# A change to a kernel

A Trainium2 kernel in raw Bass. Each change is traced through the code before it is run; then its result is given, and at the end why.

## The inputs

From the reference program:

~~~python
D_MODEL = 1024
BATCH = 1
SEQ = 256
DEPTH = 2
N_EVEN = (DEPTH + 1) // 2
N_ODD = DEPTH // 2
D_FF = 2816
NORM_EPS = 1e-6
ATTN_HEADS = 8
HEAD_DIM = 64
ATTN_WIDTH = ATTN_HEADS * HEAD_DIM
ROT_DIM = HEAD_DIM // 4
ROPE_THETA = 500000.0
MOBA_BLOCK = 256
MOBA_TOPK = 3
MOBA_Q_CHUNK = 32
LRU_WIDTH = 512
LRU_HEADS = 8
LRU_HEAD_DIM = LRU_WIDTH // LRU_HEADS
LRU_CONV = 4
LRU_C = 8.0
AB_IN = 3 * ATTN_WIDTH + 2 * LRU_WIDTH
AB_OUT = ATTN_WIDTH + LRU_WIDTH
SC_WIDTH = D_MODEL
SC_CONV = 3
D_MIX = D_MODEL
S5_WIDTH = D_MIX // 2
S5_GROUP_CH = 16
S5_GROUPS = S5_WIDTH // S5_GROUP_CH
S5_STATE = 64
S5_CHUNK = 128
GLA_WIDTH = D_MIX - S5_WIDTH
GLA_HEADS = 4
GLA_DK = GLA_WIDTH // 2
GLA_HEAD_K = GLA_DK // GLA_HEADS
GLA_HEAD_V = GLA_WIDTH // GLA_HEADS
GLA_GATE_RANK = 16
GLA_GATE_TAU = 16.0
GLA_CHUNK = 64
IN_SPLITS = (S5_WIDTH, S5_WIDTH + GLA_DK, S5_WIDTH + 2 * GLA_DK, S5_WIDTH + 2 * GLA_DK + GLA_WIDTH, S5_WIDTH + 2 * GLA_DK + 2 * GLA_WIDTH)
N_EXPERTS = 8
def setup_inputs(seed=0):
    out = dict(first_inputs(seed))
    for name, value in second_inputs(seed + 1).items():
        if name != "x":
            out[name + "_2"] = value
    return out
def setup_inputs(seed=0):
    import zlib
    import numpy as np
    out = dict(_drawn_inputs(seed))
    spreads = {}
    factors = {'lru_gate_a_b': 7.186,
     'lru_gate_x_b': 7.593,
     'mod_b_2': 3.749,
     's5_lam_re_2': 64.0,
     's5_lam_im_2': 29.344,
     's5_log_dt_2': 32.472,
     's5_b_re_2': 33.512,
     's5_b_im_2': 43.824,
     's5_c_re_2': 46.816,
     's5_c_im_2': 40.544,
     's5_b_glu_2': 51.32,
     'gla_b_alpha_2': 8.0,
     'gla_head_gain_2': 5.431,
     'moe_b_router_2': 4.804,
     'ln_ffn_b_2': 3.464}
    for name, (base, spread) in spreads.items():
        noise = np.random.default_rng([zlib.crc32(name.encode()), seed]).standard_normal(out[name].shape)
        drawn = base * np.exp(spread * noise) if base else spread * noise
        out[name] = jnp.asarray(drawn.astype(out[name].dtype))
    for name, factor in factors.items():
        out[name] = (out[name] * factor).astype(out[name].dtype)
    return out
~~~

## The kernel

This version passes the check below. Parts that the changes do not touch are left out, as marked.

~~~python
from contextlib import ExitStack
import numpy as np
import concourse.bass as bass
from concourse import mybir
F32 = mybir.dt.float32
F32R = mybir.dt.float32r
I32 = mybir.dt.int32
ALU = mybir.AluOpType
ACT = mybir.ActivationFunctionType
AX = mybir.AxisListType
P = 128
S = 256
NT = S // P
D = 1024
KD = D // P
# ... lines 16 to 19 left out
NE = 8
BLK = 1024
EPS = 1e-6
# ... lines 23 to 27 left out
SUBS = [("ffn", NF1), ("ab", 10), ("ffn", NF1), ("ffn", NF1), ("c", 11), ("ffn", NF1),
        ("mix2", 10), ("ffn", NF2), ("mix2", 10), ("moe", NE * NF2)]
START = [0]
# ... lines 31 to 34 left out
for kind, n in SUBS:
    FSTART.append(FSTART[-1] + (n if kind in ("ffn", "moe") else 0))
COLS = {}
# ... lines 38 to 44 stand in the diff
CONST = {}
_at = 0
for name, n in [("ident", P), ("amask", 3 * P), ("cos", S), ("sin", S), ("rot", P),
# ... lines 48 to 50 left out
NCONST = _at
class Chain:
    def __init__(self, eng, sem):
        self.eng, self.sem, self.n, self.reg = eng, sem, 0, 0
    def link(self, ins):
        self.n += 1
        ins.then_inc(self.sem, 1)
        self.eng.wait_ge(self.sem, self.reg + self.n)
def ge(eng, sm, n, dyn=0):
# ... lines 60 to 63 left out
def program(nc, A, out):
    with ExitStack() as ctx:
        def sb(name, shape, dt=F32):
            return ctx.enter_context(nc.sbuf_tensor(name, shape, dt))
        def sem(name):
            return ctx.enter_context(nc.semaphore(name))
# ... lines 70 to 75 left out
        X = sb("residual", [P, NT, D])
        XH, XL = sb("xT_hi", [P, KD, S], F32R), sb("xT_lo", [P, KD, S], F32R)
        MH, ML = sb("mixT_hi", [P, KD, S], F32R), sb("mixT_lo", [P, KD, S], F32R)
        ROW = sb("rows", [P, 3 * D])
        cst = sb("const", [P, NCONST])
        col = sb("cols", [P, NCOL])
        HH = [sb(f"h_hi{i}", [P, S], F32R) for i in range(2)]
        HL = [sb(f"h_lo{i}", [P, S], F32R) for i in range(2)]
        modT = sb("modT", [P, 96])
        small = sb("small", [P, 264])
# ... lines 86 to 89 left out
        scr = sb("scratch", [P, 16384])
        PA = ctx.enter_context(nc.psum_tensor("acc", [P, 4, 512], F32))
        PB = ctx.enter_context(nc.psum_tensor("work", [P, 4, 512], F32))
        def C(name, i=0, n=1):
            return col[:, COLS[name][0] + i:COLS[name][0] + i + n]
# ... lines 95 to 101 stand in the diff
        smax, nmax, ssum, srec = (small[:, 48 + 4 * i:52 + 4 * i] for i in range(4))
        gss, grs = small[:, 64:72], small[:, 72:80]
        rt = [small[:, 80 + 16 * i:96 + 16 * i].rearrange("p (t e) -> p t e", t=NT) for i in range(8)]
        rt1 = [small[:, 208 + 2 * i:210 + 2 * i] for i in range(6)]
        def view(at, n):
            return scr[:, at:at + n]
        XN = view(0, 2048).rearrange("p (t d) -> p t d", t=NT)
        XTF = view(2048, 2048).rearrange("p (k s) -> p k s", k=KD)
        TMP = view(2048, 2048).rearrange("p (t d) -> p t d", t=NT)
        SG = [view(4096 + 256 * i, 256) for i in range(2)]
        HF = [view(4608 + 256 * i, 256) for i in range(2)]
        ACC = view(5120, 2048).rearrange("p (t d) -> p t d", t=NT)
# ... lines 114 to 120 stand in the diff
        LG, VA = view(3088, 1024), view(4112, 1024).rearrange("p (t d) -> p t d", t=NT)
        PR = [view(5136 + 384 * i, 384) for i in range(2)]
# ... lines 123 to 160 left out
        XGF = view(2048, 1024)
        XGH, XGL = ([x[:, 4 * i:4 * i + 4, :].rearrange("p a (b s) -> p (a b) s", b=2) for i in range(2)]
# ... lines 163 to 169 stand in the diff
        gu_landed = [sem(f"gu_landed{i}") for i in range(2)]
        d_landed = [sem(f"d_landed{i}") for i in range(2)]
        gu_hi, d_hi, gu_lo, d_lo = sem("gu_hi"), sem("d_hi"), sem("gu_lo"), sem("d_lo")
        gu_used, d_used = sem("gu_used"), sem("d_used")
        dve_step, pool_step = sem("dve_step"), sem("pool_step")
        small_ready, c_act_done = sem("small_ready"), sem("c_act_done")
        par_exp, par_angle, par_trig, par_ready = (sem("par_" + n) for n in ("exp", "angle", "trig", "ready"))
        mod_in = [sem(f"mod_in{i}") for i in range(3)]
        mod_term, mod_sums, mod_cols, mod_copied = (sem("mod_" + n) for n in ("term", "sums", "cols", "copied"))
# ... lines 179 to 184 stand in the diff
        gt_ps = sem("gt_ps")
        a = {n: sem("ab_" + n) for n in (
            "v_sb", "rot", "roped", "scores", "masked", "nmax", "exp", "probs", "pT", "pT_sb", "av",
            "conv", "gates", "sig", "la", "ea", "neg", "root", "rec", "gelu")}
        c_x, c_y = sem("c_x_copied"), sem("c_y")
        g = {n: sem("gla_" + n) for n in (
            "vg_sb", "z", "zabs", "zexp", "diff", "exp", "qks", "scores", "masked", "o", "sq",
            "root", "gout", "og", "oT")}
        s = {n: sem("s5_" + n) for n in (
            "table", "c_ready", "bu", "bu_used", "states", "prod", "prod2", "y", "ysum", "gelu", "yh", "yl", "sig", "gated")}
        logits, route_d, route_e, out_done = (sem(n) for n in ("logits", "route_d", "route_e", "out_done"))
        gu_landed4 = [gu_landed[N0 % 2], gu_landed[(N0 + 1) % 2], sem("gu_landed2"), sem("gu_landed3")]
# ... lines 197 to 199 left out
        moe_s = {n: sem("moe_" + n) for n in (
            "chosen", "ranks", "routed", "onehots", "gathered", "wT", "xg_f", "xg_h", "xg_l", "y", "scattered",
            "acc", "wT_sb", "hf", "hT", "hh")}
# ... lines 203 to 210 left out
        MOD_AT = [0, 2, 3, 7]
        MOD_START = [START[b] for b in MOD_AT]
        SECOND = 6
        def tile2(x):
# ... lines 215 to 233 stand in the diff
                load(3, j * 2)
            if N0 % 2:
                load(N0 - 1)
            def load_moe_gu(i, dyn=0):
                k, n = i % 4, N0 + i
                if i < 2:
                    sp.wait_ge(gu_lo, n - 1)
                elif i < 4:
                    sp.wait_ge(s["ysum"], 8)
                else:
                    ge(sp, gu_lo, n - 3, dyn)
                sp.dma_start(RAW_GU[k] if k > 1 else RAW_GU[k][:, :], A["w_gu"][dyn + n]).then_inc(gu_landed4[k], 16)
            def load_moe_d(i, dyn=0):
# ... lines 247 to 251 left out
                sp.dma_start(RAW_D[k] if k > 1 else RAW_D[k][:, :], A["w_d"][dyn + n]).then_inc(d_landed4[k], 16)
# ... lines 253 to 260 left out
                    load_moe_d(i - LATER, j * 4)
            for i in range(NE * NF2, NE * NF2 + 3):
# ... lines 263 to 271 stand in the diff
                k = n % 2
                act.wait_ge(gu_landed[k], dyn * 8 + 16 * (n // 2 + 1))
                ge(act, gu_used, n - 1, dyn)
                act.activation(wh_gu[k][:, :, :, :].rearrange("p a k n -> p (a k n)"), raw_gu[k][:, :],
                               ACT.Copy).then_inc(gu_hi, 1)
            def hi_d(n, dyn=0):
                k = n % 2
                act.wait_ge(d_landed[k], dyn * 8 + 16 * (n // 2 + 1))
                ge(act, d_used, n - 1, dyn)
                act.activation(wh_d[k][:, :], raw_d[k][:, :], ACT.Copy).then_inc(d_hi, 1)
            def hi(n, dyn=0):
                hi_gu(n, dyn)
                hi_d(n, dyn)
            sums = [0]
            def squares(t, src, bias=None):
                ge(act, sq_done, sums[0])
# ... lines 288 to 296 stand in the diff
                    act.wait_ge(small_ready, 1)
                else:
                    act.wait_ge(act_table, tables[0])
                act.activation(small[:, 5:6], ones, f).then_inc(act_table, 1)
                tables[0] += 1
# ... lines 302 to 341 stand in the diff
                        hi_gu(n + 1, at)
                        ge(act, gu_used, n + 1, at)
                        act.activation(SG[n % 2], PB[:, n % 2, 0:S], ACT.Silu).then_inc(silu_done, 1)
                        hi_d(n + 1, at)
# ... lines 346 to 349 left out
            def mix_hi(dst, src):
                act.activation(dst, src, ACT.Copy).then_inc(mix_h, 1)
            def parameters():
                act.activation(s5p[:, 0, :], C("ldt", 0, 32), ACT.Exp).then_inc(par_exp, 1)
# ... lines 354 to 361 left out
            def ab(b):
# ... lines 363 to 367 left out
                def exps(h):
                    act.wait_ge(a["nmax"], h + 1)
                    for q, (at, n) in enumerate(((0, P), (P, S))):
                        m = 2 * (h % 2) + q
                        act.activation(PR[h % 2][:, at:at + n], PR[h % 2][:, at:at + n], ACT.Exp,
                                       bias=nmax[:, m:m + 1], accum_out=ssum[:, m:m + 1]).then_inc(a["exp"], 1)
# ... lines 374 to 468 left out
            def moe(b):
# ... lines 470 to 473 left out
                def step(i, at, width):
                    n = N0 + i
                    act.wait_ge(gu_used, at + (n + 1))
                    act.activation(SG[n % 2][:, 0:width], PB[:, n % 2, 0:width], ACT.Silu).then_inc(silu_done, 1)
                    if i < NF2 - 1:
                        moe_hi_gu(i + 2, at)
                        moe_hi_d(i, at)
                    else:
                        moe_hi_d(i, at)
                        moe_hi_gu(i + 2, at)
                def steps(e, width):
# ... lines 485 to 489 left out
                with act.Fori(0, NE // 2) as pair:
                    for r in range(2):
                        e = pair * 2 + r
                        count = act.value_load(members[:, bass.ds(e, 1)], min_val=0, max_val=S)
                        with act.If(count <= P):
                            steps(e, P)
                            gathered(r + 1, pair * 2)
                            act.wait_ge(d_used, e * NF2 + (N0 + NF2))
                            act.activation(YS, tile2(PA[:, 0:2, :]), ACT.Copy).then_inc(moe_s["y"], 1)
# ... lines 499 to 506 stand in the diff
                    ffn(START[b], 0, nf)
                elif kind == "ab":
# ... lines 509 to 517 left out
        def _(dve):
            chain = Chain(dve, dve_step)
            link = chain.link
            TT, TS, STT = dve.tensor_tensor, dve.tensor_scalar, dve.scalar_tensor_tensor
            def lo_gu(n, dyn=0):
                k = n % 2
                ge(dve, gu_hi, n + 1, dyn)
                wh, wl = (w[k][:, :, :, :].rearrange("p a k n -> p (a k n)") for w in (wh_gu, wl_gu))
                TT(wl, raw_gu[k][:, :], wh.bitcast(F32), ALU.subtract).then_inc(gu_lo, 1)
            def lo_d(n, dyn=0):
                k = n % 2
                ge(dve, d_hi, n + 1, dyn)
                TT(wl_d[k][:, :], raw_d[k][:, :], wh_d[k][:, :].bitcast(F32), ALU.subtract).then_inc(d_lo, 1)
            def lo(n, dyn=0):
                lo_gu(n, dyn)
                lo_d(n, dyn)
            def parameters():
                def q(i):
                    return s5p[:, i, :]
                re, im = C("re", 0, 32), C("im", 0, 32)
# ... lines 538 to 576 left out
                TS(lru_k, d_, -LRU_C, None, ALU.mult).then_inc(par_ready, 1)
            def modulation(i):
                v = slice(24 * i, 24 * i + 24)
# ... lines 580 to 672 stand in the diff
                dve.wait_ge(mix_h, mixed[0])
                TT(dst, src, hi_part.bitcast(F32), ALU.subtract).then_inc(mix_l, 1)
            def product(n, part):
                dve.wait_ge(d_used if part == 2 else gu_used, n + 1)
# ... lines 677 to 770 left out
            def gla(b):
# ... lines 772 to 774 left out
                copies = scaled + [to(KG[:, 0:S]), to(KG[:, S:2 * S]), to(AL)] + [to(UT[:, t, :]) for t in range(4)]
                i = 0
# ... lines 777 to 782 stand in the diff
                    if u == 4:
                        product(U + 4, 0)
                        dve.tensor_copy(VG, PA[:, 0:2, :]).then_inc(g["vg_sb"], 1)
                        dve.tensor_copy(GO, PA[:, 2:4, :]).then_inc(g["vg_sb"], 1)
# ... lines 787 to 790 left out
                STT(LT, BT, -1.0, BT, ALU.mult, ALU.max).then_inc(g["zabs"], 1)
# ... lines 792 to 845 left out
                for t in range(NT):
                    tok = slice(t * P, (t + 1) * P)
                    mix_lo(ML[:, 4:8, tok], PB[:, 2 + t, :].rearrange("p (k s) -> p k s", k=4), MH[:, 4:8, tok])
            def s5(b):
# ... lines 850 to 896 left out
                TT(XL[:, 0:4, :], YT, XH[:, 0:4, :].bitcast(F32), ALU.subtract).then_inc(s["yl"], 1)
# ... lines 898 to 904 left out
                if b == SECOND:
                    lo_d(U + 10)
            def moe(b):
                L, key, oh1, oh2, comb, tmp, bias, w8 = rt
# ... lines 909 to 914 stand in the diff
                dve.memset(small[:, 220:240], -1.0)
                dve.memset(small[:, 240:260], 0.0)
                dve.wait_ge(router_in, 16 * 3)
# ... lines 918 to 1035 left out
                            dense(e)
                        xg_lo(r + 1, pair * 2)
# ... lines 1038 to 1050 stand in the diff
                elif kind == "c":
                    cmix(b)
                elif kind == "mix2":
# ... lines 1054 to 1059 left out
        def _(pool):
            chain = Chain(pool, pool_step)
            link = chain.link
            TT = pool.tensor_tensor
            def table(n):
# ... lines 1065 to 1089 left out
                pool.memset(small[:, 6:7], 0.0).then_inc(s["table"], 1)
            def modulation(i):
                if i == 0:
                    pool.wait_ge(c_act_done, 1)
                pool.wait_ge(xt_l, 4 * (MOD_AT[i] + 1))
                def load(n, dyn=0):
                    if i or n >= 3:
                        ge(pool, mod_term, 24 * i + n - 2, dyn)
                    pool.dma_start(MW[n % 3], A["w_mod"][dyn + (24 * i + n)]).then_inc(mod_in[n % 3], 16)
# ... lines 1099 to 1105 stand in the diff
                    else:
                        link(pool.tensor_scalar(MW[n % 3], MW[n % 3], c, None, ALU.mult))
                        TT(acc, acc, MW[n % 3], ALU.add).then_inc(mod_term, 1)
                    pool.wait_ge(mod_term, 24 * i + n + 1)
                    if n + 3 < 24:
                        load(n + 3)
                pool.memset(small[:, 7:8], 0.0).then_inc(mod_sums, 1)
            pool.dma_start(rt[6], A["router_b"]).then_inc(router_in, 16)
            pool.dma_start(rt[7], A["first"]).then_inc(router_in, 16)
            pool.dma_start(RW[:, :, :], A["router_w"]).then_inc(router_in, 16)
            for b, (kind, _) in enumerate(SUBS):
# ... lines 1117 to 1154 left out
                if kind == "moe":
                    pool.dma_start(EARLIER, A["earlier"]).then_inc(moe_in, 16)
                    pool.dma_start(SLOT, A["slot"]).then_inc(moe_in, 16)
                pool.dma_start(ROW[:, D:2 * D], A["ln_g"][b - SECOND:b - SECOND + 1, :].broadcast_to([P, D])).then_inc(ln_in, 16)
                pool.dma_start(ROW[:, 2 * D:3 * D], A["ln_b"][b - SECOND:b - SECOND + 1, :].broadcast_to([P, D])).then_inc(ln_in, 16)
# ... lines 1160 to 1164 left out
        def _(pe):
            def mm3(out_, w, m, start, stop):
# ... lines 1167 to 1175 stand in the diff
            def d_block(n, out_, mh, ml):
                k_ = n % 2
                wh, wl = (w[k_][:, :].rearrange("p (k n) -> p k n", k=KD) for w in (wh_d, wl_d))
# ... lines 1179 to 1181 left out
            def flat(n, part):
                k = n % 2
# ... lines 1184 to 1211 stand in the diff
                    pe.wait_ge(mod_copied, MOD_AT.index(b) + 1)
                for k in range(KD):
# ... lines 1214 to 1216 left out
            def gate_up(n, dyn=0):
                ge(pe, gu_lo, n + 1, dyn)
                gu_block(n, 0, PB[:, n % 2, 0:S], XH, XL)
                gu_block(n, 1, PB[:, n % 2, S:2 * S], XH, XL).then_inc(gu_used, 1)
            def down(n, dyn, f, fdyn, start, stop):
                ge(pe, d_lo, n + 1, dyn)
                ge(pe, h_ready, f + 1, fdyn)
                row_block(n, 2, (HH[n % 2], HL[n % 2]), start, stop).then_inc(d_used, 1)
# ... lines 1225 to 1231 stand in the diff
                gate_up(n0 + 1, dyn)
                down(n0, dyn, f0, fdyn, True, False)
                with pe.Fori(0, nf // 2 - 1) as j:
# ... lines 1235 to 1245 stand in the diff
                if parts[1]:
                    last = parts[1](n, 1)
                last.then_inc(gu_used, 1)
                pe.wait_ge(d_lo, n + 1)
                parts[2](n, 2).then_inc(d_used, 1)
# ... lines 1251 to 1272 left out
            def project(b, first):
# ... lines 1274 to 1276 left out
                if b >= SECOND:
                    pe.wait_ge(s["sig"], 4 * (b - SECOND) // 2 + 4)
# ... lines 1279 to 1281 left out
            def ab(b):
# ... lines 1283 to 1287 left out
                unit(U + 3, v[1:4])
                unit(U + 4, [T, T, T])
# ... lines 1290 to 1295 stand in the diff
                last.then_inc(a["rot"], 1)
                pe.wait_ge(a["roped"], 1)
# ... lines 1298 to 1347 left out
            def mix2(b):
# ... lines 1349 to 1361 left out
                def pair_scores(q, k, pair):
                    for t in range(2):
                        for h in range(4):
                            hp, tok = slice(64 * (h % 2), 64 * (h % 2) + 64), (h // 2) * S + t * P
# ... lines 1366 to 1371 left out
                for j in range(8):
# ... lines 1373 to 1377 left out
                    for h in range(4):
                        hp, tok = slice(64 * (h % 2), 64 * (h % 2) + 64), (h // 2) * S
# ... lines 1380 to 1423 left out
                def glu(j):
                    def block_(n_, part):
                        wh, wl = (w.rearrange("p (k n) -> p k n", k=4) for w in flat(n_, part))
                        for c in range(2):
                            m = slice(c * P, (c + 1) * P)
                            for k in range(4):
                                last = mm3(PB[:, 2 * j + c, 0:S], (wh[:, k, m], wl[:, k, m]),
                                           (XH[:, k, :], XL[:, k, :]), k == 0, k == 3)
                        return last
                    return block_
# ... lines 1434 to 1439 stand in the diff
                                         start=k == 0, stop=k == KD - 1)
                last.then_inc(logits, 1)
# ... lines 1442 to 1504 left out
                def wide_gate_up(i, at):
                    n = N0 + i
                    pe.wait_ge(gu_lo, at + (n + 1))
                    gu_block(n, 0, PB[:, n % 2, 0:S], XH, XL).then_inc(moe_s["hT"], 1)
                    gu_block(n, 1, PB[:, n % 2, S:2 * S], XH, XL).then_inc(gu_used, 1)
                def wide_down(i, at, start, stop):
# ... lines 1511 to 1517 stand in the diff
                    pe.wait_ge(moe_s["wT_sb"], e + 2)
                    wide_gate_up(1, at)
                    pe.wait_ge(moe_s["acc"], e + 2)
# ... lines 1521 to 1569 left out
def kernel(**inputs):
    import concourse.bacc as bacc
    from concourse.bass_utils import run_bass_kernel_spmd
    I = {k: np.asarray(v) for k, v in inputs.items()}
# ... lines 1574 to 1604 left out
    put_list(START[1], [tcol(w, j) for j in range(8)] + [wide(v, i) for i in range(4)]
             + [tcol(w, j) for j in range(12, 19)] + [None, tcol(w, 19)] + out3(o))
# ... lines 1607 to 1618 left out
    def cols(x):
        return np.asarray(x, np.float32).reshape(-1, P).T
    parts = {
        "c": cols(I["c_2"][0]), "norm_pre": cols(I["norm_pre"]), "conv_w": cols(I["lru_conv_w"][0]),
        "conv_b": cols(I["lru_conv_b"][0]), "ga_b": cols(I["lru_gate_a_b"]), "gx_b": cols(I["lru_gate_x_b"]),
        "lam": cols(I["lru_lambda"][0]), "c_conv": cols(I["c_conv_w"][0]), "mod_b": cols(I["mod_b_2"]),
# ... lines 1625 to 1630 stand in the diff
    half = 8
    inv = 500000.0 ** (-np.arange(0, 16, 2, dtype=np.float32) / np.float32(16))
    ang = np.arange(S, dtype=np.float32)[:, None] * inv.astype(np.float32)[None, :]
# ... lines 1634 to 1647 left out
    consts = np.concatenate([tables[n].astype(np.float32) for n in CONST], axis=1)
# ... lines 1649 to 1683 left out
~~~

## The check

Each version is built for the chip and then run in the instruction-level simulator with its race detector on. The run must end, and the outputs must be finite and agree with the reference within bounds. A version can fail by a data race, a semaphore race, a deadlock, NaN or inf, wrong values, a read of memory that it has not written, or a refusal by the build. The simulator fills memory that was never written with NaN and refuses most reads of bytes that still belong to an earlier tile.

## Change 1, to the kernel above

~~~diff
--- before.py
+++ after.py
@@ -38,7 +38,8 @@
 _at = 0
 for name, n in [("c", KD), ("norm_pre", 6 * KD), ("conv_w", 16), ("conv_b", 4), ("ga_b", 4),
                 ("gx_b", 4), ("lam", 4), ("c_conv", 3 * KD), ("mod_b", 96), ("s5_d", 8),
-                ("glu_b", 8), ("alpha_b", 4), ("re", 32), ("im", 32), ("ldt", 32)]:
+                ("glu_b", 8), ("alpha_b", 4), ("re", 32), ("im", 32), ("ldt", 32),
+                ("ln_g", 3 * KD), ("ln_b", 3 * KD)]:
     COLS[name] = (_at, n)
     _at += n
 NCOL = _at
@@ -95,7 +96,7 @@
         def K(name):
             return cst[:, CONST[name][0]:CONST[name][0] + CONST[name][1]]
         ident = K("ident")
-        ones, eps_rms, eps_ln = (small[:, i:i + 1] for i in range(3))
+        ones, eps_rms, eps_ln, eps_half = (small[:, i:i + 1] for i in range(4))
         ss, rs, mu, nmu = (small[:, 8 + 2 * i:10 + 2 * i] for i in range(4))
         lru_k, lru_t = small[:, 16:20], [small[:, 20 + 4 * i:24 + 4 * i] for i in range(5)]
         c_act = small[:, 40:48]
@@ -114,7 +115,7 @@
         JUNK = view(7168, 1024)
         E = view(8192, 8192).rearrange("p (c t s) -> p c t s", c=2, t=16)
         ET = view(5120, 2048)
-        MACC = view(0, 3072)
+        MACC = [view(8192, 3072)] * 3 + [view(0, 3072)]
         MW = [view(12288 + 1024 * i, 1024) for i in range(3)]
         QK = view(0, 2048).rearrange("p (k s) -> p k s", k=8)
         LX = view(2048, 1040).rearrange("p (k s) -> p k s", k=4)
@@ -163,7 +164,8 @@
                     for x in (MH, ML))
         place, share = (small[:, 220 + 20 * i:240 + 20 * i].rearrange("p (t e) -> p t e", t=NT) for i in range(2))
         members = s5i[0:1, 0:NE]
-        cols_in, consts_in, x_in, router_in = (sem(n) for n in ("cols_in", "consts_in", "x_in", "router_in"))
+        cols_in, consts_in, router_in = (sem(n) for n in ("cols_in", "consts_in", "router_in"))
+        x_in = [sem(f"x_in{t}") for t in range(NT)]
         gain_in, lruw_in, ln_in, headgain_in, alphaw_in = (
             sem(n) for n in ("gain_in", "lruw_in", "ln_in", "headgain_in", "alphaw_in"))
         s5b_in, s5c_in = [sem(f"s5b_in{i}") for i in range(2)], sem("s5c_in")
@@ -179,6 +181,7 @@
         silu_done, h_ready = sem("silu_done"), sem("h_ready")
         sq_done, root_done, x_done, mean_done = (sem(n) for n in ("sq_done", "root_done", "x_done", "mean_done"))
         x_first, gained, act_table = sem("x_first"), sem("gained"), sem("act_table")
+        y_first, ident_in, xt_raw = sem("y_first"), sem("ident_in"), sem("xt_raw")
         xn_done, xt_ps, xt_f, xt_h, xt_l = (sem(n) for n in ("xn_done", "xt_ps", "xt_f", "xt_h", "xt_l"))
         t_evac = sem("t_evac")
         mix_h, mix_l = sem("mix_h"), sem("mix_l")
@@ -215,19 +218,32 @@
             return x.rearrange("p a b -> p (a b)")
         def c_bank(n, i):
             return (PA if n % 2 else PB)[:, i, 0:S]
+        def turned(t, k):
+            if t == 0:
+                return PB[:, k // 4, (k % 4) * P:(k % 4 + 1) * P]
+            bank = (PB[:, 2, :], PB[:, 3, :], PA[:, 0, :], PA[:, 1, :])[k // 2]
+            return bank[:, (k % 2) * P:(k % 2 + 1) * P]
+        TURNS = [(0, range(0, 4)), (0, range(4, 8))] + [(1, range(2 * j, 2 * j + 2)) for j in range(4)]
+        def in_ln(b):
+            m = 48 * ((b - SECOND) // 2) + 24 * (b % 2)
+            if b == len(SUBS) - 1:
+                return lambda k: (C("conv_w", 8 + k), C("conv_w", k))
+            return lambda k: (modT[:, m + 8 + k:m + 9 + k], modT[:, m + k:m + k + 1])
         block = ctx.enter_context(nc.Block())
         @block.sync
         def _(sp):
+            for t in range(NT):
+                sp.dma_start(X[:, t, :], A["x"][t * P:(t + 1) * P, :]).then_inc(x_in[t], 16)
+            sp.dma_start(cst[:, 0:P], A["consts"][:, 0:P]).then_inc(ident_in, 16)
             sp.dma_start(col[:, :], A["cols"]).then_inc(cols_in, 16)
-            sp.dma_start(cst[:, :], A["consts"]).then_inc(consts_in, 16)
             def load(n, dyn=0):
                 k = n % 2
                 ge(sp, gu_lo, n - 1, dyn)
                 sp.dma_start(raw_gu[k][:, :], A["w_gu"][dyn + n]).then_inc(gu_landed[k], 16)
                 ge(sp, d_lo, n - 1, dyn)
                 sp.dma_start(raw_d[k][:, :], A["w_d"][dyn + n]).then_inc(d_landed[k], 16)
-            sp.dma_start(X[:, :, :], A["x"].rearrange("(t p) d -> p t d", p=P)).then_inc(x_in, 16)
             load(0)
+            sp.dma_start(cst[:, P:NCONST], A["consts"][:, P:NCONST]).then_inc(consts_in, 16)
             load(1)
             with sp.Fori(0, (N0 - 2) // 2) as j:
                 load(2, j * 2)
@@ -263,9 +279,10 @@
                 if i < NE * NF2 + 2:
                     load_moe_gu(i)
                 load_moe_d(i - LATER)
-            sp.wait_ge(x_done, len(SUBS))
-            sp.dma_start(out.rearrange("(t p) d -> p t d", p=P), X[:, :, :]).then_inc(out_done, 16)
-            sp.wait_ge(out_done, 16)
+            for t in range(NT):
+                sp.wait_ge(x_done if t else x_first, len(SUBS))
+                sp.dma_start(out[t * P:(t + 1) * P, :], X[:, t, :]).then_inc(out_done, 16)
+            sp.wait_ge(out_done, 16 * NT)
         @block.scalar
         def _(act):
             def hi_gu(n, dyn=0):
@@ -288,9 +305,9 @@
                 act.activation(JUNK, src, ACT.Square, accum_out=ss[:, t:t + 1],
                                **({} if bias is None else {"bias": bias})).then_inc(sq_done, 1)
                 sums[0] += 1
-            def root(eps, v=slice(0, NT)):
+            def root(eps, t, scale=1.0 / D):
                 act.wait_ge(sq_done, sums[0])
-                act.activation(rs[:, v], ss[:, v], ACT.Sqrt, bias=eps, scale=1.0 / D).then_inc(root_done, 1)
+                act.activation(rs[:, t:t + 1], ss[:, t:t + 1], ACT.Sqrt, bias=eps, scale=scale).then_inc(root_done, 1)
             tables = [0]
             def load_table(f):
                 if tables[0] == 0:
@@ -302,40 +319,74 @@
             def pre(b):
                 if b < SECOND:
                     if b == 0:
-                        act.wait_ge(x_in, 16)
                         act.wait_ge(small_ready, 1)
                     for t in range(NT):
                         if b:
                             act.wait_ge(x_done if t else x_first, b)
+                        else:
+                            act.wait_ge(x_in[t], 16)
                         squares(t, X[:, t, :])
-                        root(eps_rms, slice(t, t + 1))
+                        root(eps_rms, t)
                     if b == 0:
-                        hi(0)
+                        act.wait_ge(cols_in, 16)
+                        hi_gu(0)
                     if SUBS[b][0] == "ffn":
                         load_table(ACT.Silu)
-                    for j in range(4):
-                        act.wait_ge(xt_ps, 4 * b + j + 1)
-                        for k in (2 * j, 2 * j + 1):
-                            last = act.activation(XH[:, k, :], PB[:, j, (k % 2) * S:(k % 2 + 1) * S], ACT.Copy,
+                    for j, (t, ks) in enumerate(TURNS):
+                        act.wait_ge(xt_ps, 6 * b + j + 1)
+                        for k in ks:
+                            last = act.activation(XH[:, k, t * P:(t + 1) * P], turned(t, k), ACT.Copy,
                                                   scale=C("norm_pre", 8 * b + k))
                         last.then_inc(xt_h, 1)
+                    if b == 0:
+                        act.activation(c_act, C("c", 0, KD), ACT.Silu).then_inc(c_act_done, 1)
+                        hi_d(0)
                     return
-                for j in range(4):
-                    act.wait_ge(xt_f, 4 * (b - SECOND) + j + 1)
-                    act.activation(XH[:, 2 * j:2 * j + 2, :], XTF[:, 2 * j:2 * j + 2, :], ACT.Copy).then_inc(xt_h, 1)
+                if SUBS[b][0] == "ffn":
+                    load_table(ACT.Silu)
+                c, coeff = b - SECOND, in_ln(b)
+                def modulated(j):
+                    t, ks = TURNS[j]
+                    act.wait_ge(xt_ps, 6 * b + j + 1)
+                    for k in ks:
+                        scale, bias = coeff(k)
+                        last = act.activation(XTF[:, k, t * P:(t + 1) * P], turned(t, k), ACT.Identity,
+                                              bias=bias, scale=scale)
+                    last.then_inc(xt_f, 1)
+                def high(j):
+                    t, ks = TURNS[j]
+                    v, tok = slice(ks[0], ks[-1] + 1), slice(t * P, (t + 1) * P)
+                    if j in (3, 5):
+                        act.wait_ge(xt_raw, 2 * c + j // 2)
+                    else:
+                        act.wait_ge(xt_f, 4 * c + (1, 2, 3, 0, 4, 0)[j])
+                    act.activation(XH[:, v, tok], XTF[:, v, tok], ACT.Copy).then_inc(xt_h, 1)
+                if b > SECOND:
+                    act.wait_ge(xn_done, 2 * b)
+                for j in (0, 1):
+                    modulated(j)
+                high(0)
+                high(1)
+                modulated(2)
+                high(2)
+                modulated(4)
+                for j in (3, 4, 5):
+                    high(j)
             def post(b):
                 load_table(ACT.Sqrt)
                 if b < SECOND:
-                    act.wait_ge(d_used, START[b + 1])
-                    squares(0, tile2(PA[:, 0:2, :]))
-                    act.wait_ge(gained, b + 1)
-                    squares(1, tile2(PA[:, 2:4, :]))
-                    root(eps_rms)
+                    for t in range(NT):
+                        act.wait_ge(gained, 2 * b + t + 1)
+                        squares(t, tile2(PA[:, 2 * t:2 * t + 2, :]))
+                        if b in (1, 4):
+                            root(eps_rms, t)
+                        else:
+                            root(eps_half, t, 4.0 / D)
                 else:
                     for t in range(NT):
                         act.wait_ge(mean_done, 2 * (b - SECOND) + t + 1)
                         squares(t, TMP[:, t, :], nmu[:, t:t + 1])
-                    root(eps_ln)
+                        root(eps_ln, t)
             def ffn(n0, dyn, nf):
                 def steps(at):
                     for n in (n0, n0 + 1):
@@ -499,8 +550,6 @@
                         with act.Else():
                             steps(e, S)
                             gathered(r + 1, pair * 2)
-            act.wait_ge(cols_in, 16)
-            act.activation(c_act, C("c", 0, KD), ACT.Silu).then_inc(c_act_done, 1)
             for b, (kind, nf) in enumerate(SUBS):
                 pre(b)
                 if kind == "ffn":
@@ -580,93 +629,135 @@
                 dve.wait_ge(mod_cols, i + 1)
                 TT(modT[:, v], PB[:, 2, 0:24], C("mod_b", 24 * i, 24), ALU.add).then_inc(mod_copied, 1)
                 dve.wait_ge(mod_copied, i + 1)
-                v = slice(24 * i + 8, 24 * i + 16)
+                shift, v = slice(24 * i, 24 * i + 8), slice(24 * i + 8, 24 * i + 16)
                 link(TS(modT[:, v], modT[:, v], 1.0, None, ALU.add))
+                if i:
+                    gain, bias = C("ln_g", 8 * i - 8, 8), C("ln_b", 8 * i - 8, 8)
+                    new_shift, new_scale = (modT[:, shift], modT[:, v]) if i < 3 else (C("conv_w", 0, 8), C("conv_w", 8, 8))
+                    link(TT(bias, bias, modT[:, v], ALU.mult))
+                    TT(new_shift, modT[:, shift], bias, ALU.add)
+                    link(TT(new_scale, modT[:, v], gain, ALU.mult))
             roots = [0]
-            def rstd(v=slice(0, NT)):
+            def rstd(t):
                 roots[0] += 1
                 dve.wait_ge(root_done, roots[0])
-                link(dve.reciprocal(rs[:, v], rs[:, v]))
+                link(dve.reciprocal(rs[:, t:t + 1], rs[:, t:t + 1]))
             def pre(b):
                 if b < SECOND:
                     for t in range(NT):
-                        rstd(slice(t, t + 1))
+                        rstd(t)
                         TS(XN[:, t, :], X[:, t, :], rs[:, t:t + 1], None, ALU.mult).then_inc(xn_done, 1)
+                        if t == 0 and b - 1 in MOD_AT:
+                            modulation(MOD_AT.index(b - 1))
                     if b == 0:
-                        lo(0)
-                    for j in range(4):
-                        dve.wait_ge(xt_h, 4 * b + j + 1)
-                        for k in (2 * j, 2 * j + 1):
-                            last = STT(XL[:, k, :], PB[:, j, (k % 2) * S:(k % 2 + 1) * S], C("norm_pre", 8 * b + k),
-                                       XH[:, k, :].bitcast(F32), ALU.mult, ALU.subtract)
+                        lo_gu(0)
+                    for j, (t, ks) in enumerate(TURNS):
+                        dve.wait_ge(xt_h, 6 * b + j + 1)
+                        for k in ks:
+                            tok = slice(t * P, (t + 1) * P)
+                            last = STT(XL[:, k, tok], turned(t, k), C("norm_pre", 8 * b + k),
+                                       XH[:, k, tok].bitcast(F32), ALU.mult, ALU.subtract)
+                        if t:
+                            last.then_inc(xt_l, 1)
+                    if b == 0:
+                        lo_d(0)
+                    return
+                coeff = in_ln(b)
+                def modulated(j):
+                    t, ks = TURNS[j]
+                    dve.wait_ge(xt_ps, 6 * b + j + 1)
+                    for k in ks:
+                        last = TS(XTF[:, k, t * P:(t + 1) * P], turned(t, k), *coeff(k), ALU.mult, ALU.add)
+                    last.then_inc(xt_raw, 1)
+                def low(j):
+                    t, ks = TURNS[j]
+                    v, tok = slice(ks[0], ks[-1] + 1), slice(t * P, (t + 1) * P)
+                    dve.wait_ge(xt_h, 6 * b + (1, 2, 3, 4, 5, 6)[j])
+                    last = TT(XL[:, v, tok], XTF[:, v, tok], XH[:, v, tok].bitcast(F32), ALU.subtract)
+                    if t:
                         last.then_inc(xt_l, 1)
-                    return
-                m = 48 * ((b - SECOND) // 2) + 24 * (b % 2)
-                for j in range(4):
-                    dve.wait_ge(xt_ps, 4 * b + j + 1)
-                    for k in (2 * j, 2 * j + 1):
-                        last = TS(XTF[:, k, :], PB[:, j, (k % 2) * S:(k % 2 + 1) * S],
-                                  modT[:, m + 8 + k:m + 9 + k], modT[:, m + k:m + k + 1], ALU.mult, ALU.add)
-                    last.then_inc(xt_f, 1)
-                for j in range(4):
-                    dve.wait_ge(xt_h, 4 * b + j + 1)
-                    TT(XL[:, 2 * j:2 * j + 2, :], XTF[:, 2 * j:2 * j + 2, :],
-                       XH[:, 2 * j:2 * j + 2, :].bitcast(F32), ALU.subtract).then_inc(xt_l, 1)
-                dve.wait_ge(xt_l, 4 * (b + 1))
+                if b > SECOND:
+                    dve.wait_ge(xn_done, 2 * b)
+                low(0)
+                low(1)
+                modulated(3)
+                low(2)
+                modulated(5)
+                for j in (3, 4, 5):
+                    low(j)
+            def residual(b):
+                for t in range(NT):
+                    last = TT(X[:, t, :], XN[:, t, :], ROW[:, D:2 * D], ALU.mult)
+                link(last)
+                for t in range(NT):
+                    TT(X[:, t, :], X[:, t, :], ROW[:, 2 * D:3 * D], ALU.add).then_inc(x_done if t else x_first, 1)
+                dve.wait_ge(x_done, b)
             def post(b):
                 if b < SECOND:
                     dve.wait_ge(gain_in, 16 * (b + 1))
-                    dve.wait_ge(d_used, START[b + 1])
-                    TT(TMP[:, 1, :], tile2(PA[:, 2:4, :]), ROW[:, 0:D], ALU.mult).then_inc(gained, 1)
-                    dve.wait_ge(sq_done, 4 * b + 3)
-                    link(TT(TMP[:, 0, :], tile2(PA[:, 0:2, :]), ROW[:, 0:D], ALU.mult))
-                    rstd()
-                    if b not in (1, 4):
-                        link(TS(rs, rs, 0.5, None, ALU.mult))
                     for t in range(NT):
+                        if t:
+                            dve.wait_ge(d_used, START[b + 1])
+                        else:
+                            dve.wait_ge(y_first, b + 1)
+                        TT(TMP[:, t, :], tile2(PA[:, 2 * t:2 * t + 2, :]), ROW[:, 0:D], ALU.mult).then_inc(gained, 1)
+                    dve.wait_ge(gained, 2 * b + 2)
+                    for t in range(NT):
+                        rstd(t)
                         STT(X[:, t, :], TMP[:, t, :], rs[:, t:t + 1], X[:, t, :],
                             ALU.mult, ALU.add).then_inc(x_done if t else x_first, 1)
                     dve.wait_ge(x_done, b + 1)
                     return
                 n = b - SECOND
-                moe_sum = SUBS[b][0] == "moe"
+                final = b == len(SUBS) - 1
                 dve.wait_ge(gt_ps, n + 1)
                 link(TS(ROW[:, 0:D], tile2(PB[:, 2:4, :]), 1.0, None, ALU.add))
-                if moe_sum:
-                    dve.wait_ge(moe_s["acc"], NE + 2)
-                else:
-                    dve.wait_ge(d_used, START[b + 1])
                 for t in range(NT):
-                    y = ACC[:, t, :] if moe_sum else tile2(PA[:, 2 * t:2 * t + 2, :])
-                    last = TT(TMP[:, t, :], y, ROW[:, 0:D], ALU.mult)
-                link(last)
-                for t in range(NT):
+                    if final:
+                        dve.wait_ge(moe_s["acc"], NE + 2)
+                    elif t:
+                        dve.wait_ge(d_used, START[b + 1])
+                    else:
+                        dve.wait_ge(y_first, b + 1)
+                    y = ACC[:, t, :] if final else tile2(PA[:, 2 * t:2 * t + 2, :])
+                    link(TT(TMP[:, t, :], y, ROW[:, 0:D], ALU.mult))
                     link(STT(TMP[:, t, :], X[:, t, :], ALPHA, TMP[:, t, :], ALU.mult, ALU.add,
                              accum_out=mu[:, t:t + 1]))
                     TS(nmu[:, t:t + 1], mu[:, t:t + 1], -1.0 / D, None, ALU.mult).then_inc(mean_done, 1)
                 dve.wait_ge(mean_done, 2 * n + 2)
                 dve.wait_ge(ln_in, 32 * (n + 1))
                 for t in range(NT):
-                    last = STT(X[:, t, :], TMP[:, t, :], nmu[:, t:t + 1], ROW[:, D:2 * D], ALU.add, ALU.mult)
-                link(last)
-                rstd()
-                for t in range(NT):
+                    rstd(t)
+                    if not final:
+                        TS(XN[:, t, :], TMP[:, t, :], nmu[:, t:t + 1], rs[:, t:t + 1],
+                           ALU.add, ALU.mult).then_inc(xn_done, 1)
+                        continue
+                    link(STT(X[:, t, :], TMP[:, t, :], nmu[:, t:t + 1], ROW[:, D:2 * D], ALU.add, ALU.mult))
                     STT(X[:, t, :], X[:, t, :], rs[:, t:t + 1], ROW[:, 2 * D:3 * D],
                         ALU.mult, ALU.add).then_inc(x_done if t else x_first, 1)
-                dve.wait_ge(x_done, b + 1)
             def ffn(n0, dyn, nf, f0, fdyn):
                 steps, reg = chain.n, chain.reg
-                with dve.Fori(0, nf // 2) as j:
-                    at, chain.n, chain.reg = dyn + j * 2, steps, reg + j * 4
-                    for r, n in enumerate((n0, n0 + 1)):
-                        k = n % 2
-                        lo_gu(n + 1, at)
-                        dve.wait_ge(silu_done, fdyn + j * 2 + (f0 + r + 1))
-                        link(TT(HF[k], SG[k], PB[:, k, S:2 * S], ALU.mult))
-                        link(dve.tensor_copy(HH[k][:, :], HF[k]))
-                        TT(HL[k][:, :], HF[k], HH[k][:, :].bitcast(F32), ALU.subtract).then_inc(h_ready, 1)
-                        lo_d(n + 1, at)
-                chain.n, chain.reg = steps + 2 * nf, reg
+                def step(r, j, late=None):
+                    n = n0 + r
+                    k = n % 2
+                    lo_gu(n + 1, dyn + j)
+                    if late is not None:
+                        residual(late)
+                    dve.wait_ge(silu_done, fdyn + j + (f0 + r + 1))
+                    link(TT(HF[k], SG[k], PB[:, k, S:2 * S], ALU.mult))
+                    link(dve.tensor_copy(HH[k][:, :], HF[k]))
+                    TT(HL[k][:, :], HF[k], HH[k][:, :].bitcast(F32), ALU.subtract).then_inc(h_ready, 1)
+                    lo_d(n + 1, dyn + j)
+                first = 0
+                if n0 == START[SECOND + 1]:
+                    step(0, 0, late=SECOND + 1)
+                    step(1, 0)
+                    first, steps, reg = 1, chain.n, chain.reg
+                with dve.Fori(0, nf // 2 - first) as j:
+                    chain.n, chain.reg = steps, reg + j * 4
+                    for r in (2 * first, 2 * first + 1):
+                        step(r, j * 2)
+                chain.n, chain.reg = steps + 4 * (nf // 2 - first), reg
             mixed = [0]
             def mix_lo(dst, src, hi_part):
                 mixed[0] += 1
@@ -777,6 +868,8 @@
                 dve.wait_ge(s["table"], n + 1)
                 for u, blocks in enumerate(((0, 1, 2), (0, 1), (), (), (1, 2), (0, 2))):
                     lo(U + u + 1)
+                    if u == 0 and b > SECOND:
+                        residual(b)
                     for part in blocks:
                         evac(b, i, copies[i], U + u, part)
                         i += 1
@@ -909,6 +1002,7 @@
                 m1, m2, d, ed, w1, w2 = rt1
                 def over(x):
                     return x.unsqueeze(2).broadcast_to([P, NT, NE])
+                residual(b)
                 dve.memset(ACC, 0.0).then_inc(moe_s["acc"], 1)
                 dve.memset(WGT_T, 0.0).then_inc(moe_s["wT_sb"], 1)
                 dve.memset(YS, 0.0).then_inc(moe_s["y"], 1)
@@ -1038,13 +1132,14 @@
                 add_up(NE + 1, NE + 1)
             dve.memset(ones, 1.0)
             dve.memset(eps_rms, EPS)
+            dve.memset(eps_half, 4.0 * EPS)
             dve.memset(eps_ln, LN_EPS).then_inc(small_ready, 1)
             dve.wait_ge(cols_in, 16)
             for b, (kind, nf) in enumerate(SUBS):
                 pre(b)
                 if kind == "ffn":
                     ffn(START[b], 0, nf, FSTART[b], 0)
-                    if b in MOD_AT:
+                    if b == SECOND + 1:
                         modulation(MOD_AT.index(b))
                 elif kind == "ab":
                     ab(b)
@@ -1099,7 +1194,7 @@
                 for n in range(3):
                     load(n)
                 for n in range(24):
-                    acc, c = MACC[:, (n // 8) * BLK:(n // 8 + 1) * BLK], c_act[:, n % 8:n % 8 + 1]
+                    acc, c = MACC[i][:, (n // 8) * BLK:(n // 8 + 1) * BLK], c_act[:, n % 8:n % 8 + 1]
                     pool.wait_ge(mod_in[n % 3], 16 * (8 * i + n // 3 + 1))
                     if n % 8 == 0:
                         pool.tensor_scalar(acc, MW[n % 3], c, None, ALU.mult).then_inc(mod_term, 1)
@@ -1167,9 +1262,13 @@
                 pe.matmul(out_, w[0], m[0], start=start, stop=False)
                 pe.matmul(out_, w[0], m[1], start=False, stop=False)
                 return pe.matmul(out_, w[1], m[0], start=False, stop=stop)
+            fresh = [None]
             def gu_block(n, half, out_, mh, ml, ks=KD):
                 k_ = n % 2
+                b, fresh[0] = fresh[0], None
                 for k in range(ks):
+                    if b is not None and k % 2 == 0:
+                        pe.wait_ge(xt_l, 4 * b + k // 2 + 1)
                     last = mm3(out_, (wh_gu[k_][:, half, k, :], wl_gu[k_][:, half, k, :]),
                                (mh[:, k, :], ml[:, k, :]), k == 0, k == ks - 1)
                 return last
@@ -1184,28 +1283,31 @@
                 if part == 2:
                     return wh_d[k][:, :], wl_d[k][:, :]
                 return tuple(w[k][:, part].rearrange("p k n -> p (k n)") for w in (wh_gu, wl_gu))
-            def row_block(n, part, lhs, start, stop):
+            def row_block(n, part, lhs, start, stop, whole=True):
                 wh, wl = flat(n, part)
                 for t in range(NT):
                     for h in range(2):
                         last = mm3(PA[:, 2 * t + h, :], tuple(x[:, t * P:(t + 1) * P] for x in lhs),
                                    (wh[:, h * 512:(h + 1) * 512], wl[:, h * 512:(h + 1) * 512]), start, stop)
+                    if t == 0 and stop and whole:
+                        last.then_inc(y_first, 1)
                 return last
             def pre(b):
                 if b == 0:
-                    pe.wait_ge(consts_in, 16)
-                src = XN if b < SECOND else X
+                    pe.wait_ge(ident_in, 16)
+                src = X if b == SECOND else XN
                 for t in range(NT):
-                    if b < SECOND:
-                        pe.wait_ge(xn_done, 2 * b + t + 1)
+                    if b == SECOND:
+                        pe.wait_ge(x_done if t else x_first, b)
                     else:
-                        pe.wait_ge(x_done if t else x_first, b)
+                        pe.wait_ge(xn_done, 2 * (b if b < SECOND else b - 1) + t + 1)
+                    if t and b and b - 1 in MOD_AT[0:3]:
+                        pe.wait_ge(mod_copied, MOD_AT.index(b - 1) + 1)
                     for k in range(KD):
-                        at = (k % 2) * S + t * P
-                        last = pe.transpose(PB[:, k // 2, at:at + P], src[:, t, k * P:(k + 1) * P], ident)
-                        if t and k % 2:
+                        last = pe.transpose(turned(t, k), src[:, t, k * P:(k + 1) * P], ident)
+                        if k % 4 == 3 or (t and k % 2):
                             last.then_inc(xt_ps, 1)
-                pe.wait_ge(xt_l, 4 * (b + 1))
+                fresh[0] = b
             def gate_rows(b):
                 m = 48 * ((b - SECOND) // 2) + 24 * (b % 2) + 16
                 if b in MOD_AT:
@@ -1225,7 +1327,7 @@
             def mod_columns(i):
                 pe.wait_ge(mod_sums, i + 1)
                 for k in range(24):
-                    last = pe.matmul(PB[:, 2, k:k + 1], MACC[:, k * P:(k + 1) * P], ones, start=True, stop=True)
+                    last = pe.matmul(PB[:, 2, k:k + 1], MACC[i][:, k * P:(k + 1) * P], ones, start=True, stop=True)
                 last.then_inc(mod_cols, 1)
             def ffn(n0, dyn, nf, f0, fdyn):
                 gate_up(n0, dyn)
@@ -1235,11 +1337,12 @@
                     for r in (2, 3):
                         gate_up(n0 + r, dyn + j * 2)
                         down(n0 + r - 1, dyn + j * 2, f0 + r - 1, fdyn + j * 2, False, False)
-                if n0 in MOD_START:
+                if n0 == START[SECOND + 1]:
                     mod_columns(MOD_START.index(n0))
-                if n0 == START[SECOND + 1]:
                     gate_rows(SECOND + 1)
                 down(n0 + nf - 1, dyn, f0 + nf - 1, fdyn, False, True)
+                if n0 in MOD_START[0:3]:
+                    mod_columns(MOD_START.index(n0))
             def unit(n, parts):
                 pe.wait_ge(gu_lo, n + 1)
                 last = parts[0](n, 0)
@@ -1290,6 +1393,7 @@
                 unit(U + 5, [T, T, T])
                 unit(U + 6, [T, None, T])
                 pe.wait_ge(t_evac, 16)
+                pe.wait_ge(consts_in, 16)
                 for k in range(8):
                     last = pe.matmul(PB[:, k // 2, (k % 2) * S:(k % 2 + 1) * S], K("rot"), QK[:, k, :],
                                      start=True, stop=True)
@@ -1434,6 +1538,8 @@
                 unit(U + 6, [glu(0), None, glu(1)])
                 project(b, U + 7)
             def moe(b):
+                fresh[0] = None
+                pe.wait_ge(xt_l, 4 * (b + 1))
                 for t in range(NT):
                     for k in range(KD):
                         last = pe.matmul(PB[:, 2, 8 * t:8 * t + 8], XTF[:, k, t * P:(t + 1) * P], RW[:, k, :],
@@ -1511,7 +1617,7 @@
                     n = N0 + i
                     pe.wait_ge(d_lo, at + (n + 1))
                     pe.wait_ge(h_ready, at + (M0 + i + 1))
-                    row_block(n, 2, (HH[n % 2], HL[n % 2]), start, stop).then_inc(d_used, 1)
+                    row_block(n, 2, (HH[n % 2], HL[n % 2]), start, stop, whole=False).then_inc(d_used, 1)
                 def dense(e):
                     at = e * NF2
                     wide_gate_up(0, at)
@@ -1625,6 +1731,8 @@
         "s5_d": cols(I["s5_d_2"]), "glu_b": cols(I["s5_b_glu_2"]), "alpha_b": cols(I["gla_b_alpha_2"]),
         "re": cols(I["s5_lam_re_2"]), "im": cols(I["s5_lam_im_2"]),
         "ldt": cols(np.repeat(I["s5_log_dt_2"].reshape(-1), 64)),
+        "ln_g": cols(np.stack([I["ln_mix_g_2"], I["ln_ffn_g_2"]], 1).reshape(4, D)[0:3]),
+        "ln_b": cols(np.stack([I["ln_mix_b_2"], I["ln_ffn_b_2"]], 1).reshape(4, D)[0:3]),
     }
     col = np.concatenate([parts[n] for n in COLS], axis=1)
     assert col.shape == (P, NCOL)
~~~

### Trace

1. Hunks in order.
- COLS gains `ln_g` and `ln_b`, 24 columns each; `parts` gains both.
- `eps_half` is `small[:, 3:4]`.
- `MACC` becomes a list: scratch 8192..11264 for modulations 0 to 2, scratch 0..3072 for modulation 3.
- `x_in` splits per half; `ident_in`, `y_first` and `xt_raw` are new.
- `turned`, `TURNS`: the transposes go to PB banks 0 and 1 (t=0), and to PB 2, PB 3, PA 0, PA 1 (t=1), in six turns.
- sp: loads are reordered and the output is stored per half.
- act: `pre`, `post` and `root` are rewritten, `c_act` moves.
- dve: `modulation` moves and folds the norm gain in; `rstd`, `pre`, `post` are rewritten; `residual` is deferred; the first FFN steps at b=7 are peeled.
- pe: `fresh` waits, `y_first`, sources XN or X, `mod_columns` after the last `down`.

2. Counts. `xt_ps` rises at k=3 and k=7 for t=0 and at each odd k for t=1: 2 + 4 = 6, matching `6 * b + j + 1`. `xt_h` has one per turn, 6. `xt_l` rises only for t=1, 4 per sublayer, so pool's `4 * (MOD_AT[i] + 1)` still holds. `xt_raw` rises at turns 3 and 5, 2 per sublayer; `high` waits `2 * c + j // 2`, that is 1 and 2. `xt_f` rises four times (turns 0, 1, 2, 4) against `4 * c + 1, 2, 3, 4`. `xn_done` is 12 after b=5, 14 after `post(6)`; at b=7, `2 * b` is 14, and at b=9 it is 18 = 12 + 6. All agree.

3. Do the halved norms keep their value? sqrt(4*ss/D + 4*EPS) is twice the old root, so its reciprocal is half. `eps_half` is memset before the `eps_ln` memset that raises `small_ready`, in the same queue, as `eps_rms` is. `b in (1, 4)` keep the full root. Equal.

4. Folded norm: bias*(1+scale)+shift and (1+scale)*gain. For i=3 the results go to the `conv_w` columns 0..15, matching `in_ln(9)`, which reads 8+k as scale and k as shift. For i=1, `m` at b=7 is 24, its modT block. b=6 takes i=0 unfolded on plain X. Values agree.

5. Modulations 0 to 2. PE runs `mod_columns` after the last `down` and writes PB bank 2. DVE's `modulation` at b=1, 3, 4 waits `mod_cols`, copies, and raises `mod_copied`; PE's t=1 transposes, which overwrite PB 2, wait `mod_copied`. `c_act` now follows the xt_h loop in act's `pre(0)`, after `cols_in`. Pool waits `c_act_done` but act waits on nothing of pool there. No cycle.

6. Do the t=1 transposes overwrite PA banks 0 and 1 while the previous `post` reads them? ACT's squares precede `root_done`, DVE's gained products precede `xn_done`, and PE waits `xn_done` (at b=6, `x_done`). Those reads end first. Next, `gu_block` waits `xt_l` per pair of k before its first read of that pair; DVE's queue and its `xt_h` waits put XH and the t=0 half before that count. Closed for the FFN; which parts the mixers pass first is in unseen lines.

7. Scratch reuse at the start of the second half. `XTF = view(2048, 2048)` and `TMP = view(2048, 2048)` are the same bytes. XTF[:, k, :] starts at 2048 + 256k, so k=0..3 covers TMP[:, 0, :] (2048..3072) and k=4..7 covers TMP[:, 1, :] (3072..4096). Formerly DVE wrote XTF, on the same queue as the TMP readers. Now ACT writes it in `modulated(0)`, `(1)`, `(2)`, `(4)`. Which wait keeps ACT behind DVE's last TMP reads?

8. For b > SECOND: `act.wait_ge(xn_done, 2 * b)`. Both `TS(XN[:, t, :], TMP[:, t, :], ...)` raise it, so at b=7, 8, 9 ACT starts after TMP is finished with. That closes those three sublayers.

9. For b = 6 the guard `if b > SECOND` skips this wait. `post(5)` on DVE runs `rstd(0)`, then STT reading TMP[:, 0, :] with `x_first` to 6, then `rstd(1)`, then STT reading TMP[:, 1, :] with `x_done` to 6. PE's `pre(6)` at t=0 waits only `x_done if t else x_first` >= 6, that is x_first, transposes k=0..7 of X[:, 0, :], and raises `xt_ps` to 37 after k=3 and 38 after k=7. It waits x_done only after that, for t=1.

10. ACT after `post(5)` (root for t=1 issued) enters `pre(6)`; mix2 skips the table load. `modulated(0)` waits 37 and writes XTF k=0..3, ordered after the t=0 STT through x_first and PE. `modulated(1)` waits 38 and writes XTF[:, 4:8, 0:128], floats 3072..3200, 3328..3456, and so on, all inside TMP[:, 1, :]. Its chain reaches DVE only through x_first = 6, raised by the t=0 STT. The t=1 STT comes later on DVE and signals only x_done, which nothing on ACT's path has waited for.

11. Could another link order them? ACT gives `root_done` to DVE, the wrong direction. `gained` 12, which ACT waited in `post(5)`, precedes the STT. `xt_ps` 38 is issued before PE's x_done wait. The architecture page of the Trainium skill says that engines run in parallel and order only through semaphores. So ACT's write and DVE's read of TMP[:, 1, :] are unordered. In time, after x_first DVE still has a reciprocal and a 1024-element fp32 pass over TMP, while PE needs eight 128-wide transposes and ACT four small writes, so the windows are near each other.

12. A second deferral: `residual(7)` reads XN (0..2048) inside DVE's first peeled step, after `pre(7)` has raised `xt_l` to 32. Pool's `modulation(3)` starts on `xt_l` >= 32 and writes `MACC[3]` at 0..3072. Only a wait on `x_done` 7 in pool before it would order these; pool's lines before the `ln_g` loads are left out, so this stays open.

13. Remaining places. `ident` lands under `ident_in`, which PE waits; `rot` waits `consts_in`. `y_first` rises once per sublayer where `stop` and `whole` hold; the MoE passes `whole=False`. `router` reads XTF after `xt_l` of 40, which follows every XTF write. The output stores wait `x_first` and `x_done` of 10, and both rise once per sublayer, the late ones through `residual`. Nothing else is found.

14. Weighing. The fault in steps 9 to 11 needs no unseen line: at sublayer 6 ACT's second turn overwrites the TMP half that DVE's last residual update of sublayer 5 may still read. Step 12 lies later and is only possible. The forecast is that the race detector reports an unordered access to the shared XTF/TMP scratch at the start of sublayer 6.

Verdict before the run: it fails with a data race (chance of passing: 12 in 100).

### Result

The version failed with a data race.

~~~text
RaceCondition: Single-core race (core 0)
WRITE(scratch) without proper synchronization with prior op READ(scratch) which is DVE instruction #854, but this WRITE is only synchronized with DVE instructions through #852.
Prior Instruction I-2885 : DVE TensorScalarPtr wait:S[dve_step]>=304 out=[dt.float32@residual_set+1024:[[2048, 128], [1, 1024]]] in=[dt.float32@scratch_set+3072:[[16384, 128], [1, 1024]], dt.float32@small_set+11:[[264, 128], [1, 1]], dt.float32@residual_set+1024:[[2048, 128], [1, 1024]]] op0=AluOpType.mult reverse0=False op1=AluOpType.add reverse1=False apply_transpose=False is_tensor_scalar_addr=False is_scalar_tensor_tensor=True is_tensor_tensor_scan=False negate_second_output=False  update:S[x_done]++1
Current Instruction I-903 : ACT Activation wait:S[xt_ps]>=38 out=[dt.float32@scratch_set+3072:[[16384, 128], [1, 128]]] in=[dt.float32@work_set+512:[[2048, 128], [1, 128]], dt.float32@modT_set+4:[[96, 128], [1, 1]], dt.float32@modT_set+12:[[96, 128], [1, 1]], 0] func=ActivationFunctionType.Identity 
~~~

## Trying a fix

Steps 9 to 11 found it: ACT I-903, released by `xt_ps` 38, writes `scratch` 3072, which DVE I-2885 reads before raising `x_done`. ACT must wait for `x_done` 6. Step 12's hazard, `MACC[3]` over XN, gets Pool a wait for `x_done` 7.

~~~diff
--- before.py
+++ after.py
@@ -364,4 +364,6 @@
                 if b > SECOND:
                     act.wait_ge(xn_done, 2 * b)
+                else:
+                    act.wait_ge(x_done, b)
                 for j in (0, 1):
                     modulated(j)
@@ -1187,4 +1189,6 @@
                 if i == 0:
                     pool.wait_ge(c_act_done, 1)
+                else:
+                    pool.wait_ge(x_done, MOD_AT[i])
                 pool.wait_ge(xt_l, 4 * (MOD_AT[i] + 1))
                 def load(n, dyn=0):
~~~

`x_done` reaches 6 with the last TMP read of `post(5)`, so ACT's XTF writes follow it. `residual(7)` raises `x_done` to 7 after its XN reads, so Pool's sums follow those. Neither increment needs later ACT or Pool work in the printed lines, so a deadlock is unlikely. The main risk is another fault in sublayers 6 to 9, where deferred residuals and early bank reuse meet mixer lines left out; a pass is likelier than not. Chance of passing: 66 in 100.

The patched version passed the check.

The run confirms that both waits together pass without deadlock, in simulation, not run on a chip. The ACT hunk cures the race but also holds `modulated(0)`, which `x_first` already ordered; before `modulated(1)` would do. "Step 12's hazard" was left open there: the Pool hunk guesses at left-out lines, untested alone. "Neither increment needs later ACT" is false: `residual(7)` follows `lo_gu`, which waits for the `gu_hi` that ACT raises in `ffn` of sublayer 7, after its own new wait.

## Why change 1 failed

Before the change DVE wrote XTF itself, on the queue that reads TMP, and `post(5)` ended with a wait for `x_done` 6. Moving the write to ACT lost both. The deciding rule, that engines order only through semaphores, is the one step 11 takes from the Trainium skill's architecture page, and the message shows the missing edge: the write is ordered after DVE instructions only through #852, and the read is #854. A chip has the same unordered accesses: if ACT wins, the t=1 residual takes transposed values; how often that happens was not measured.

The trace in hindsight. Steps 9 to 11 decided it: the skipped guard and the `x_done` edge that ACT lacks.

One step is too strong. Step 12: "Only a wait on `x_done` 7". `residual` raises `x_first` after both of its reads of XN, so a wait on `x_first` 7 would order them too.

Step 6 left the mixers' first parts to unseen lines; the patched version's run found no fault there. Step 12's doubt about Pool's write to `MACC[3]` against `residual(7)` rested on left-out Pool lines. The patched version adds a wait for `x_done` there, so its pass does not tell whether those lines already ordered the two.

To carry over. When a write to a scratch view moves to another engine, list every view on the same bytes and check that the new writer is ordered, directly or through other engines' semaphores, after the last uses of the bytes it overwrites, including in the first iteration that a guard skips.
